# A change to a kernel

A Trainium2 kernel in raw Bass. Each change is traced through the code before it is run; then its result is given, and at the end why.

## The inputs

From the reference program:

~~~python
D_MODEL = 1024
BATCH = 1
SEQ = 1024
DEPTH = 1
N_MIXERS = 4
RMS_EPS = 1e-6
Q_BLOCK = 128
SSD_D_INNER = 2 * D_MODEL
SSD_HEAD_DIM = 64
SSD_HEADS = SSD_D_INNER // SSD_HEAD_DIM
SSD_GROUPS = 8
SSD_HEADS_PER_GROUP = SSD_HEADS // SSD_GROUPS
SSD_STATE = 128
SSD_CONV = 4
SSD_CHUNK = 128
SSD_CONV_DIM = SSD_D_INNER + 2 * SSD_GROUPS * SSD_STATE
SSD_IN_DIM = SSD_D_INNER + SSD_CONV_DIM + SSD_HEADS
SB_HEAD_DIM = 64
SB_HEADS = D_MODEL // SB_HEAD_DIM
LRU_WIDTH = 1408
LRU_BLOCKS = 16
LRU_BLOCK_DIM = LRU_WIDTH // LRU_BLOCKS
LRU_CONV = 4
LRU_C = 8.0
DIFF_HEAD_DIM = 64
DIFF_HEADS = D_MODEL // (2 * DIFF_HEAD_DIM)
ROPE_THETA = 10000.0
MOE_GROUPS = 4
MOE_EXPERTS_PER_GROUP = 8
MOE_EXPERTS = MOE_GROUPS * MOE_EXPERTS_PER_GROUP
MOE_TOP_K = 2
MOE_FF = 512
MOE_ROW_BLOCK = 128
kernel_name = 'hybrid_ssd_stickbreak_rglru_diffattn_hmoe'
~~~

The reference program's inputs, by name, type and shape:

~~~text
x: float32 [1, 1024, 1024]
positions: int32 [1, 1024]
norm_mix: float32 [1, 1024]
norm_ffn: float32 [1, 1024]
ssd_w_in: float32 [1, 1024, 6176]
ssd_conv_w: float32 [1, 4, 4096]
ssd_conv_b: float32 [1, 4096]
ssd_dt_bias: float32 [1, 32]
ssd_a_log: float32 [1, 32]
ssd_d: float32 [1, 32]
ssd_norm: float32 [1, 2048]
ssd_w_out: float32 [1, 2048, 1024]
sb_w_in: float32 [0, 1024, 3072]
sb_w_out: float32 [0, 1024, 1024]
lru_w_in: float32 [0, 1024, 2816]
lru_conv_w: float32 [0, 4, 1408]
lru_conv_b: float32 [0, 1408]
lru_w_rg: float32 [0, 16, 88, 88]
lru_b_rg: float32 [0, 16, 88]
lru_w_ig: float32 [0, 16, 88, 88]
lru_b_ig: float32 [0, 16, 88]
lru_lambda: float32 [0, 1408]
lru_w_out: float32 [0, 1408, 1024]
diff_w_in: float32 [0, 1024, 3072]
diff_q_norm: float32 [0, 64]
diff_k_norm: float32 [0, 64]
diff_lam_q1: float32 [0, 64]
diff_lam_k1: float32 [0, 64]
diff_lam_q2: float32 [0, 64]
diff_lam_k2: float32 [0, 64]
diff_sub_norm: float32 [0, 128]
diff_w_out: float32 [0, 1024, 1024]
moe_w_group: float32 [1, 1024, 4]
moe_b_group: float32 [1, 4]
moe_w_expert: float32 [1, 1024, 32]
moe_b_expert: float32 [1, 32]
moe_w_gate: float32 [1, 32, 1024, 512]
moe_w_up: float32 [1, 32, 1024, 512]
moe_w_down: float32 [1, 32, 512, 1024]
~~~

## The kernel

This version passes the check below. Parts that the changes do not touch are left out, as marked.

~~~python
from contextlib import ExitStack
import concourse.bass as bass
from concourse import mybir
ALU = mybir.AluOpType
ACT = mybir.ActivationFunctionType
AX = mybir.AxisListType
F32 = mybir.dt.float32
F32R = mybir.dt.float32r
I32 = mybir.dt.int32
U32 = mybir.dt.uint32
BF16 = mybir.dt.bfloat16
P = 128
# ... lines 13 to 91 left out
def mamba(nc, hacc, rt, weights, xg, spare, x, norm_w, w_in, conv_w, conv_b, dt_bias, a_log, d_skip, y_norm, w_out, acum_dram,
# ... lines 93 to 95 left out
    NT = T // P
# ... lines 97 to 102 left out
    with ExitStack() as ctx:
# ... lines 104 to 123 left out
        S = sb("S", [P, 2, GCH])
# ... lines 125 to 211 left out
        tcb_done = sem("tcb_done")
        btok_done = sem("btok_done")
        xdt_steps = sem("xdt_steps")
        cbm_done = sem("cbm_done")
# ... lines 216 to 258 left out
        def nxt(G, n=1):
# ... lines 260 to 262 left out
        def wait(eng, s, G, per, add):
            if G[0] is None and G[1] * per + add <= 0:
                return
            eng.wait_ge(s, val(G, per, add))
        def states(n):
            return n if n < NT else n - 1
# ... lines 269 to 477 left out
                    nc.gpsimd.tensor_tensor(rsx[:, k:k + 1], msx[:, k:k + 1], mhalf[:, k:k + 1], ALU.pow).then_inc(rs2_done, 1)
            def route_consts():
                g = nc.gpsimd
                exact = dict(allow_small_or_imprecise_dtypes=True)
                wait(pool, conv_steps, (None, LASTG), 32, 32)
                wait(pool, proj_done, (None, LASTG), NU, NU)
                g.memset(wraw[:, :, EG:8], 0.0).then_inc(table_consts, 1)
                g.memset(biasb[:, EG:8], -3e38).then_inc(table_consts, 1)
                g.iota(rt.iota_e[:], pattern=[[1, NE]], base=0, channel_multiplier=0, **exact).then_inc(table_consts, 1)
                g.iota(rt.place_no[:], pattern=[[1, P]], base=1, channel_multiplier=0, **exact).then_inc(table_consts, 1)
                g.iota(rt.token[:], pattern=[[P, NT]], base=-int(PADROW), channel_multiplier=1, **exact
                       ).then_inc(table_consts, 1)
                g.iota(group_of, pattern=[[1, EG], [0, EPG]], base=0, channel_multiplier=0, **exact).then_inc(table_consts, 1)
                g.memset(ones16, 1.0).then_inc(table_consts, 1)
                g.tensor_copy(tri16, tri[:]).then_inc(table_consts, 1)
                g.memset(xg[:], 0.0).then_inc(table_consts, 1)
            def router_weights():
                pool.wait_ge(router_loaded, 16 * 8)
                pool.wait_ge(table_consts, 9)
                nc.gpsimd.tensor_tensor(wr, wraw, nw2[:].unsqueeze(2).to_broadcast([P, KD, LGW]), ALU.mult).then_inc(wr_done, 1)
            groups(pool, body)
            root_h(NT - 1)
        @block.scalar
        def _(act):
            def tile_high(t, half):
                slot = half
                nc.scalar.activation(wh[:, t % 2, half * 4:half * 4 + 4, :],
                                     raw[:, slot, :].rearrange("p (k n) -> p k n", k=4), ACT.Copy).then_inc(w_hi, 1)
            def free_slot(G, t):
                wait(act, proj_done, G, NU, (-1, 0, 2, 4, 6, 8)[t])
            act.wait_ge(const_steps, 4)
            nc.scalar.activation(junk[:, 0:NT], mhalf[:], ACT.Square).then_inc(table_ready, 1)
            act.wait_ge(const_steps, 8)
            act.wait_ge(table_ready, 1)
            def square_x(i):
                act.wait_ge(x_loaded[i], 16)
                if i >= 1:
                    act.wait_ge(sumsq_done, i)
                nc.scalar.activation(junk, hacc[:, i, :], ACT.Square, accum_out=ssq[:, i:i + 1]).then_inc(sumsq_done, 1)
            square_x(0)
            square_x(1)
            for i in range(NT):
                if i + 2 < NT:
                    square_x(i + 2)
                for j in range(2):
                    act.wait_ge(xT_done, 2 * i + j + 1)
                    nc.scalar.activation(uTh[:, 4 * j:4 * j + 4, i * P:(i + 1) * P],
                                         tcb_ps[j][:], ACT.Copy).then_inc(uhi_done, 1)
                if i in (1, 2):
                    act.wait_ge(raw_loaded[i - 1], 16)
                    tile_high(0, i - 1)
                if i == 3:
                    act.wait_ge(wdt_loaded, 16)
                    nc.scalar.activation(wh[:, 1], wdt.rearrange("p (k n) -> p k n", k=KD), ACT.Copy).then_inc(wd_hi, 1)
            def copy_unit(G, i):
                t, half = UNITS[i]
                wait(act, conv_steps, G, 32, 4 * (i - 1))
                if half == 1:
                    wait(act, raw_copied, G, 8, i)
                    nc.scalar.activation(xr[:, 1, 0:3], xr[:, 0, HALF:HALF + 3], ACT.Copy).then_inc(halo_copied, 1)
                else:
                    wait(act, halo_copied, G, 4, t)
                wait(act, proj_done, G, NU, i + 1)
                nc.scalar.activation(xr[:, half, 3:3 + HALF], proj_ps[i % 2][:], ACT.Copy).then_inc(raw_copied, 1)
            def tanh_unit(G, i, par):
                t, half = UNITS[i]
                cols = slice(half * HALF, half * HALF + HALF)
                if t < 4:
                    wait(act, conv_steps, G, 32, 4 * (i + 1))
                    nc.scalar.activation(xbc[:, par, t, cols], v[:], ACT.Tanh).then_inc(tanh_done, 1)
                else:
                    wait(act, proj_done, G, NU, i + 1)
                    if half == 0:
                        wait(act, gate_steps, G, 24, -12)
                    nc.scalar.activation(zs[:, t - 4, cols], proj_ps[i % 2][:], ACT.Tanh, scale=0.5
                                         ).then_inc(tanh_done, 1)
            def exp_e(G, c):
                wait(act, sub_steps, G, 32, 4 * c + 4)
                e = E[:, c % 2].rearrange("p r l -> p (r l)")
                nc.scalar.activation(e, e, ACT.Exp).then_inc(exp_done, 1)
# ... lines 558 to 564 stand in the diff
                wait(act, gate_steps, G, 24, 3 * k + 3)
                nc.scalar.activation(sq[:], ygf[:], ACT.Square).then_inc(sq_done, 1)
                for t in range(2):
                    nc.scalar.activation(y_high(G, k)[:, t, :], ygf[:, t, :], ACT.Copy, scale=nw[:, bass.ds(val(G, 2, t), 1)]
                                         ).then_inc(yhi_done, 1)
            def piece(G, what, place):
                n = FIRST_PIECES + place
                wait(act, raw_loaded[place % 2], G, 16 * CYCLE // 2, 16 * (n // 2 + 1))
                if what == "wo":
                    j = place - (0 if is_last(G) else 2)
                    nc.scalar.activation(woh[:, j // 2, (j % 2) * 512:(j % 2) * 512 + 512], raw[:, place % 2, :],
                                         ACT.Copy).then_inc(w_hi, 1)
                else:
                    H = nxt(G, 2) if place >= CYCLE else nxt(G)
                    free_slot(H, what)
                    tile_high(what, place % 2)
            def step_sizes():
                act.wait_ge(dt_steps, 3)
                nc.scalar.activation(tmp[2], tmp[2], ACT.Exp, scale=-1.0).then_inc(dt_act, 1)
                act.wait_ge(consts_loaded, 16 * 6)
                nc.scalar.activation(alogb[:], alogb[:], ACT.Exp).then_inc(dt_act, 1)
                act.wait_ge(dt_steps, 4)
                nc.scalar.activation(tmp[4], tmp[3], ACT.Ln).then_inc(dt_act, 1)
            def decays():
                flat = "p g c r -> p (g c r)"
                act.wait_ge(cum_mm, 2)
                nc.scalar.activation(acum[:].rearrange(flat), y_ps[:, 0, :], ACT.Copy).then_inc(cum_act, 1)
                nc.scalar.activation(eac[:].rearrange(flat), y_ps[:, 0, :], ACT.Exp).then_inc(cum_act, 1)
                nc.scalar.activation(dch[:].rearrange(flat), y_ps[:, 1, :], ACT.Exp).then_inc(cum_act, 1)
            def row_sums():
                flat = "p g c r -> p (g c r)"
                for j in range(2):
                    act.wait_ge(acT_mm, 2)
                    nc.scalar.activation(acs[:, j, :], st_ps[:, 0, j * P:(j + 1) * P], ACT.Copy).then_inc(acT_sb, 1)
                act.wait_ge(dt_steps, 15)
                nc.scalar.activation(dst[:].rearrange(flat), tmp[1], ACT.Exp).then_inc(cum_act, 1)
            G0 = (None, 0)
            for i in range(10):
                t, half = UNITS[i]
                if i == 8:
                    act.wait_ge(cum_act, 4)
                if t < 4:
                    copy_unit(G0, i)
                if i == 0:
                    for j in range(2):
                        act.wait_ge(dt_mm, j + 1)
                        nc.scalar.activation(dtc[:, j * HALF:(j + 1) * HALF], out_ps[j][:], ACT.Copy).then_inc(dtc_done, 1)
                    for p in range(2):
                        act.wait_ge(raw_loaded[p], 32)
                        tile_high(1, p)
                if i == 1:
                    step_sizes()
                if i == 2:
                    decays()
                if i == 3:
                    row_sums()
                tanh_unit(G0, i, 0)
                if half == 0 and t < 4:
                    act.wait_ge(proj_done, 2 * t + 2)
                    for q in (0, 1):
                        act.wait_ge(raw_loaded[q], 16 * (t + 3))
                        tile_high(t + 2, q)
                if i == 6:
                    exp_e(G0, 0)
            copy_b(G0, 0)
            exp_e(G0, 1)
            copy_b(G0, 1)
            tanh_unit(G0, 10, 0)
            for place in (0, 1):
                act.wait_ge(raw_loaded[place], 16 * (FIRST_PIECES // 2 + 1))
                act.wait_ge(proj_done, 11)
                tile_high(0, place)
            def body(G):
                plan, early, late = steps(G)
                last = is_last(G)
                prev_b = None
                for c in range(1, 9):
                    k = c - 1
                    if prev_b is not None and prev_b[1] < 8:
                        copy_unit(*prev_b)
# ... lines 645 to 717 left out
        def _(dve):
# ... lines 719 to 758 left out
                    vec.tensor_tensor(uTl[:, 4 * j:4 * j + 4, cols], tcb_ps[j][:],
                                      uTh[:, 4 * j:4 * j + 4, cols].bitcast(F32), ALU.subtract).then_inc(ulo_done, 1)
            channel_consts()
            count = [0]
            def link(ins):
                count[0] += 1
                ins.then_inc(dt_steps, 1)
                dve.wait_ge(dt_steps, count[0])
            def gcr(ap):
                return ap.rearrange("p (g c r) -> p g c r", g=GROUPS, c=NT)
            def step_sizes():
                dve.wait_ge(dtT_mm, 2)
                b4 = dtb[:].rearrange("p (g r) -> p g r", g=GROUPS)
                for c in range(NT):
                    ins = vec.tensor_tensor(gcr(tmp[0])[:, :, c], tcb_ps[c // 4][:, c % 4, P - NH:P].rearrange("p (g r) -> p g r", g=GROUPS),
                                            b4, ALU.add)
                    if c < NT - 1:
                        ins.then_inc(halved, 1)
                count[0] += 1
                ins.then_inc(dt_steps, 1)
                dve.wait_ge(dt_steps, 1)
                dve.wait_ge(halved, 5 + NT - 1)
                link(vec.tensor_scalar(tmp[1], tmp[0], 0.0, None, ALU.max))
                link(vec.scalar_tensor_tensor(tmp[2], tmp[0], -1.0, tmp[0], ALU.mult, ALU.max))
                dve.wait_ge(dt_act, 1)
                link(vec.tensor_scalar(tmp[3], tmp[2], 1.0, None, ALU.add))
                link(vec.tensor_scalar(tmp[5], tmp[3], -1.0, None, ALU.add))
                link(vec.tensor_scalar(tmp[6], tmp[5], 0.0, None, ALU.is_equal))
                link(vec.tensor_tensor(tmp[5], tmp[5], tmp[6], ALU.add))
                link(vec.reciprocal(tmp[5], tmp[5]))
                dve.wait_ge(dt_act, 3)
                link(vec.tensor_tensor(tmp[4], tmp[4], tmp[6], ALU.add))
                link(vec.tensor_tensor(tmp[4], tmp[4], tmp[5], ALU.mult))
                link(vec.tensor_tensor(tmp[4], tmp[4], tmp[2], ALU.mult))
                dflat = dtT[:].rearrange("p g c r -> p (g c r)")
                link(vec.tensor_tensor(dflat, tmp[4], tmp[1], ALU.add))
                link(vec.tensor_scalar(alogb[:], alogb[:], -1.0, None, ALU.mult))
                a4 = alogb[:].rearrange("p (g r) -> p g r", g=GROUPS)
                for g in range(GROUPS):
                    ins = vec.tensor_tensor(gcr(tmp[7])[:, g], dtT[:, g], a4[:, g:g + 1, :].to_broadcast([P, NT, R]), ALU.mult)
                    if g < GROUPS - 1:
                        ins.then_inc(halved, 1)
                dve.wait_ge(halved, 5 + NT - 1 + GROUPS - 1)
                link(ins)
            def decay_to_end():
                dve.wait_ge(cum_act, 3)
                link(vec.tensor_tensor(tmp[1], y_ps[:, 1, :], acum[:].rearrange("p g c r -> p (g c r)"), ALU.subtract))
            def conv_unit(G, i):
                t, half = UNITS[i]
                wait(dve, raw_copied, G, 8, i + 1)
                prev = i - 1 if i else -5
                wait(dve, unit_final, G, NU, prev + 1)
                n = 4 * i
                tile = (G, 2, t) if t < 2 else (G, 1, 2 * GROUPS + (t - 2) * GROUPS)
                def w(k):
                    return cw[:, k, bass.ds(val(*tile), 1)]
                vec.tensor_scalar(v[:], xr[:, half, 3:3 + HALF], w(3), w(4), ALU.mult, ALU.add
                                  ).then_inc(conv_steps, 1)
                for k in (2, 1, 0):
                    wait(dve, conv_steps, G, 32, n + 3 - k)
                    vec.scalar_tensor_tensor(v[:], xr[:, half, k:k + HALF], w(k), v[:], ALU.mult, ALU.add
                                             ).then_inc(conv_steps, 1)
            def final_unit(G, i, par):
                t, half = UNITS[i]
                cols = slice(half * HALF, half * HALF + HALF)
                wait(dve, tanh_done, G, NU, i + 1)
                if t < 4:
                    dst, src = xbc[:, par, t, cols], v[:]
                else:
                    dst, src = zs[:, t - 4, cols], proj_ps[i % 2][:]
                vec.scalar_tensor_tensor(dst, dst, 1.0, src, ALU.add, ALU.mult).then_inc(unit_final, 1)
            def sub_e(G, c):
                wait(dve, e_loaded[c % 2], G, 16 * NT // 2, 16 * (c // 2 + 1))
                a = pick(acum, G) if c < 8 else pick(acum, nxt(G))
                for r in range(R):
                    e = E[:, c % 2, r, :]
                    vec.tensor_scalar(e, e, a[:, 0, c % 8, r:r + 1], 0.0, ALU.subtract, ALU.min).then_inc(sub_steps, 1)
            def spread(tab, G, c):
                H = G if c < 8 else nxt(G)
                return pick(tab, H)[:, 0, c % 8, :].unsqueeze(2).to_broadcast([P, R, HEAD_DIM])
# ... lines 839 to 848 stand in the diff
                                  spread(dtT, G, c), ALU.mult).then_inc(xdt_steps, 1)
                wait(dve, m_done, G, NT, c)
                vec.tensor_tensor(cbm[:], tp[:, 3, :], tri[:], ALU.mult).then_inc(cbm_done, 1)
                if c == NT - 1:
                    return
                wait(dve, xdt_steps, G, 2 * NT - 1, c + 1 + states(c))
                wait(dve, st_mm, G, NT - 1, states(c - 1))
                vec.tensor_tensor(heads(xds[:, c % 2, :]), heads(xdt[:, c % 2, :]), spread(dst, G, c), ALU.mult
                                  ).then_inc(xdt_steps, 1)
            def make_m(G, c):
                wait(dve, exp_done, G, NT, c + 1)
                wait(dve, cbm_done, G, NT, c + 1)
                cb = cbm[:].unsqueeze(1).to_broadcast([P, R, P])
                vec.tensor_tensor(E[:, c % 2], E[:, c % 2], cb, ALU.mult).then_inc(m_done, 1)
            def y_and_state(G, c):
                wait(dve, y_mm, G, NT, c + 1)
                wait(dve, yT_done, G, NT, c)
                if c % NT == 0:
                    vec.tensor_copy(ysb[:], y_ps[:, 1, :]).then_inc(y_steps, 1)
                else:
                    vec.tensor_tensor(heads(ysb[:]), heads(y_ps[:, 0, :]), spread(eac, G, c), ALU.mult).then_inc(y_steps, 1)
                    wait(dve, y_steps, G, 2 * NT - 1, sums(c) + 1)
                    vec.tensor_tensor(ysb[:], ysb[:], y_ps[:, 1, :], ALU.add).then_inc(y_steps, 1)
                if c == NT - 1:
                    return
                new = S[:, (c + 1) % 2, :]
                wait(dve, st_mm, G, NT - 1, states(c + 1))
                if c % NT == 0:
                    vec.tensor_copy(new, st_ps[:, 0, :]).then_inc(s_steps, 1)
                    return
                wait(dve, s_steps, G, 2 * NT - 3, updates(c))
                vec.tensor_tensor(heads(new), heads(S[:, c % 2, :]), spread(dch, G, c), ALU.mult).then_inc(s_steps, 1)
                wait(dve, s_steps, G, 2 * NT - 3, updates(c) + 1)
                vec.tensor_tensor(new, new, st_ps[:, 0, :], ALU.add).then_inc(s_steps, 1)
            def gate(G, k):
                par = G[1] % 2
                cols = slice(k * P, k * P + P)
                wait(dve, yT_done, G, NT, k + 1)
                for t in range(2):
                    vec.scalar_tensor_tensor(ygf[:, t, :], xbc[:, par, t, cols], dsk[:, bass.ds(val(G, 2, t), 1)],
                                             st_ps[:, 1, t * P:(t + 1) * P], ALU.mult, ALU.add).then_inc(gate_steps, 1)
                wait(dve, gate_steps, G, 24, 3 * k + 2)
                wait(dve, unit_final, G, NU, 10 if k < 4 else 12)
                vec.tensor_tensor(ygf[:], ygf[:], zs[:, :, cols], ALU.mult).then_inc(gate_steps, 1)
            def gated_low(G, k):
                wait(dve, yhi_done, G, 2 * NT, 2 * k + 2)
                for t in range(2):
                    vec.scalar_tensor_tensor(y_low(G, k)[:, t, :], ygf[:, t, :], nw[:, bass.ds(val(G, 2, t), 1)],
                                             y_high(G, k)[:, t, :].bitcast(F32), ALU.mult, ALU.subtract).then_inc(ylo_done, 1)
            def mean_square(G, k):
                wait(dve, stat_mm, G, NT, k + 1)
                vec.tensor_scalar(ms[:, k % 2:k % 2 + 1], mean_square_place(G, k), 1.0 / (4 * GCH), EPS, ALU.mult, ALU.add
                                  ).then_inc(ms_done, 1)
            def add_h(G, k, n):
                j = 1 - n
                wait(dve, rstd_done, G, NT, k + 1)
                wait(dve, out_mm, G, 2 * NT, 2 * k + n + 1)
                h = hacc[:, k, j * 512:(j + 1) * 512]
                vec.scalar_tensor_tensor(h, out_ps[j][:], rstd[:, k % 2:k % 2 + 1], h, ALU.mult, ALU.add
                                         ).then_inc(h_steps, 1)
            G0 = (None, 0)
            for i in range(10):
                if UNITS[i][0] < 4:
                    conv_unit(G0, i)
                if i == 6:
                    sub_e(G0, 0)
                final_unit(G0, i, 0)
                if i == 0:
                    step_sizes()
                if i == 2:
                    decay_to_end()
            prep(G0, 0)
            make_m(G0, 0)
            sub_e(G0, 1)
            prep(G0, 1)
            y_and_state(G0, 0)
            make_m(G0, 1)
            final_unit(G0, 10, 0)
            def body(G):
                plan, early, late = steps(G)
# ... lines 929 to 1063 left out
        def _(pe):
# ... lines 1065 to 1093 left out
            def tcb(G, c):
# ... lines 1095 to 1099 left out
                wait(pe, btok_done, G, NT - 1, states(c - 1))
# ... lines 1101 to 1103 left out
                nc.tensor.matmul(out[:, 3, :], xbc[:, par, 2, cols], xbc[:, par, 3, cols], start=True, stop=True
                                 ).then_inc(tcb_done, 1)
            def scan(G, c):
# ... lines 1107 to 1118 left out
                wait(pe, xdt_steps, G, 2 * NT - 1, c + 2 + states(c))
                wait(pe, btok_done, G, NT - 1, states(c) + 1)
# ... lines 1121 to 1311 left out
    NT = T // P
# ... lines 1313 to 1399 left out
        def wait(eng, s, p, b, per, add):
            if p[0] is None and val(p, b, per, add) <= 0:
                return
            eng.wait_ge(s, val(p, b, per, add))
# ... lines 1404 to 1846 left out
~~~

## The check

Each version is built for the chip and then run in the instruction-level simulator with its race detector on. The run must end, and the outputs must be finite and agree with the reference within bounds. A version can fail by a data race, a semaphore race, a deadlock, NaN or inf, wrong values, a read of memory that it has not written, or a refusal by the build. The simulator fills memory that was never written with NaN and refuses most reads of bytes that still belong to an earlier tile.

## Change 1, to the kernel above

~~~diff
--- before.py
+++ after.py
@@ -558,7 +558,7 @@
             def copy_b(G, c):
                 if c == NT - 1:
                     return
-                wait(act, tcb_done, G, NT, c + 1)
+                wait(act, cbm_done, G, NT, c + 1)
                 wait(act, st_mm, G, NT - 1, states(c - 1))
                 nc.scalar.activation(btok[:, c % 2, :], tcb_ps[c % 2][:, 2, :], ACT.Copy).then_inc(btok_done, 1)
             def gated(G, k):
@@ -839,10 +839,7 @@
             def heads(ap):
                 return ap.rearrange("p (r q) -> p r q", r=R)
             def prep(G, c):
-                if c == NT - 1:
-                    wait(dve, tcb_done, G, NT, c + 1)
-                else:
-                    wait(dve, btok_done, G, NT - 1, states(c) + 1)
+                wait(dve, tcb_done, G, NT, c + 1)
                 wait(dve, y_mm, G, NT, c - 1)
                 tp = tcb_ps[c % 2]
                 vec.tensor_tensor(heads(xdt[:, c % 2, :]), heads(tp[:, 0:2, :].rearrange("p t q -> p (t q)")),
~~~

### Trace

1. Hunk 1: ACT `copy_b(G, c)`, reading `tcb_ps[c % 2][:, 2, :]` into `btok`, swaps its wait on `tcb_done` (PE) for `cbm_done` (DVE), same per-group count NT = 8 and target c + 1. Hunk 2: DVE `prep(G, c)`, reading slots 0:2 and 3 of the same bank, drops `btok_done` for c != 7 and always waits for `tcb_done` at c + 1.

2. The removed `btok_done` wait ordered the ACT read before the DVE reads. One `tcb_ps` tile is 4 x 128 fp32 = 2048 bytes, a whole bank, and the Trainium skill's PSUM page makes even ScalarE-read with VectorE-read in one bank and quadrant a collision. Do they still stay apart? DVE issues the `xdt` product, then `cbm` from `tp[:, 3, :]` with `.then_inc(cbm_done, 1)`. Both PSUM reads are ahead of that increment on a strict FIFO engine. The later `xds` product reads only SBUF. ACT starts after `cbm_done` reaches c + 1, so the pair is ordered, now DVE first.

3. Is ACT's slot 2 data written? The increment `.then_inc(tcb_done, 1)` sits on the slot 3 matmul, the last printed one of `tcb`; matmuls complete in program order. DVE waits for `tcb_done`, then increments `cbm_done`, so ACT inherits it.

4. Can PE overwrite the bank before the now later ACT copy? `tcb(G, c)` has `wait(pe, btok_done, G, NT - 1, states(c - 1))`. c = 2: states(1) = 1, so copy 0 is done. c = 5: 4, copies 0 to 3, and bank 1 last held chunk 3. c = 7: 6, copies 0 to 5, and chunk 5 was the last user. c = 8: states(7) = 7, copies 0 to 6, and bank 0 last held chunk 6. c = 9: states(8) = 7; bank 1 last held chunk 7, which has no copy. All exact.

5. What if the next group's chunk 0 were called as c = 0? states(-1) = -1 would give 7g - 1, one short of chunk 6's copy. The code numbers it c = 8 instead: `if c < 8 else nxt(G)` in `sub_e`, `H = G if c < 8 else nxt(G)` in `spread`, and `c % NT == 0` in `y_and_state`. The prologue does chunks 0 and 1 and the body runs c = 1 to 8, consistent with 2 to 9. The call itself is left out.

6. DVE's reads against PE's overwrite: for chunks with a copy, `btok_done` now comes after `cbm_done`, so step 4's wait covers DVE too. Chunk 7 has no copy; its prep waits for `tcb_done` at 8 exactly as before, so that case keeps its old ordering. Lines 1095 to 1099 are left out.

7. Who else used the lost wait? `scan` has its own `wait(pe, btok_done, G, NT - 1, states(c) + 1)` besides `xdt_steps`. The `btok` slot reuse keeps `st_mm` at states(c - 1) in `copy_b`; the `xds` slot has the same wait. No printed reader of `btok` loses cover.

8. Counts: `cbm_done` rises once per chunk, 8 per group. For c = 8 in group g the wait is 8g + 9, the first increment of the next group. c = 7 returns early on ACT without needing one. There is one incrementing engine, and the waits are monotone.

9. Deadlock: ACT now waits for DVE. Prologue ACT: `tanh_unit` 0 to 9, `copy_b(0)`, `exp_e(1)`, `copy_b(1)`, `tanh_unit(10)`. DVE: `final_unit` 0 to 9, `prep(0)`, `make_m(0)`, `sub_e(1)`, `prep(1)`, `y_and_state(0)`, `make_m(1)`, `final_unit(10)`. `copy_b(0)` needs cbm 1, available after `tanh_unit(9)`. `make_m(0)` needs exp 1, issued at i == 6. `exp_e(1)` needs `sub_steps` 8, before `prep(1)`. `copy_b(1)` needs cbm 2, and `prep(1)` needs `tcb_done` 2, `m_done` 1 and `y_mm` 0. `y_and_state(0)` needs scan 0, hence copy 0 only. There is no cycle.

10. Body: `prep(c)` waits for `y_mm` c - 1, that is scan c - 2, whose btok count is already reached by earlier copies. A cycle would need ACT to issue `copy_b(c)` ahead of an instruction that DVE wants, directly or through PE, before `prep(c)`, such as a tanh, exponential, square or raw copy. Those orders are in left-out lines, so this remains open.

11. `mean_square_place` is also left out; a statistic placed in a `tcb_ps` bank is not shown.

12. No printed line yields a fault. The riskiest access is ACT's later slot 2 read against PE's rewrite two chunks on, closed by `wait(pe, btok_done, G, NT - 1, states(c - 1))`. The remaining risk is a body-order deadlock, then an unseen bank user. The forecast is a pass.

Verdict before the run: it passes the check (chance of passing: 71 in 100).

### Result

The version passed the check. It also gave the right result on a Trainium2 chip.

## Why change 1 passed

A near version failed with a data race:

~~~text
PsumBankConflict: PSUM bank conflict (core 0): DVE READ(tcb0) and the earlier Activation READ(tcb0) both use PSUM bank 2, partitions 0-31, and nothing orders them: the earlier instruction is Activation instruction #73 and engine DVE is only synchronized with Activation instructions through #72.
Prior Instruction I-1187 : ACT Activation wait:S[tcb_done]>=1 out=[dt.float32@btok_set:[[256, 128], [1, 128]]] in=[dt.float32@tcb0_set+256:[[512, 128], [1, 128]], 0, 1, 0] func=ActivationFunctionType.Copy  update:S[btok_done]++1
[cut]
~~~

From that version to this one:

~~~diff
--- before.py
+++ after.py
@@ -559,5 +559,5 @@
                 if c == NT - 1:
                     return
-                wait(act, tcb_done, G, NT, c + 1)
+                wait(act, cbm_done, G, NT, c + 1)
                 wait(act, st_mm, G, NT - 1, states(c - 1))
                 nc.scalar.activation(btok[:, c % 2, :], tcb_ps[c % 2][:, 2, :], ACT.Copy).then_inc(btok_done, 1)
~~~

In the passing version, ScalarE and VectorE both read the bank `tcb_ps[c % 2]`: `copy_b` takes slot 2, and `prep` takes slots 0:2 and slot 3. The old `btok_done` wait in `prep` put ScalarE first, and this change removes it.

The new line `wait(act, cbm_done, G, NT, c + 1)` puts VectorE first instead. `cbm_done` is incremented by the product that reads `tp[:, 3, :]`, issued behind the `xdt` product on VectorE's strict FIFO. PE's reuse stays covered by `wait(pe, btok_done, G, NT - 1, states(c - 1))`, since each copy now follows both VectorE reads. Chunk 7 has no copy, so that wait does not cover its VectorE reads; its `prep` waits as it did before.

The near version has the same `prep` but keeps `wait(act, tcb_done, G, NT, c + 1)` in `copy_b`. Both engines then start on `tcb_done`. The message shows this: I-1187 waits `S[tcb_done]>=1`, reads `tcb0_set+256` (slot 2, chunk 0), and nothing orders it with a VectorE read of bank 2. The VectorE instruction is not named; likely it is the `xdt` product of `prep(G0, 0)`.

The rule is in the message and in the Trainium skill's PSUM page: two engines in one bank and quadrant collide, reads against reads included.

The trace in hindsight. The forecast was right. Step 2 decided it: the read pair stays ordered through `cbm_done`, which is the very pair the near version's message reports. Step 4's counts recompute: the targets 1, 4, 6, 7 and 7 for c = 2, 5, 7, 8 and 9 each cover the last copy from that bank.

Step 9's prologue order also stands. Step 5's call numbering, step 6's chunk 7 case, step 10's body order and step 11's `mean_square_place` rested on left-out lines. The pass settles that the body does not deadlock and that the checker finds no unordered user of the bank. The chip run gave the right result too.

To carry over. When a wait between two engines that read different slots of one PSUM bank is removed, check that another wait orders the two reads, and that the semaphore guarding the matmul's reuse of the bank now follows both.
